# A change to a kernel

A Trainium2 kernel in raw Bass. Each change is traced through the code before it is run; then its result is given, and at the end why.

## The reference

~~~python
import jax, jax.numpy as jnp
from jax import lax
import numpy as np
D_MODEL = 2048
BATCH = 1
SEQ = 256
DEPTH = 1
N_HEADS = 16
HEAD_DIM = 128
ATTN_WIDTH = N_HEADS * HEAD_DIM
MOBA_BLOCK = 256
MOBA_TOPK = 3
Q_CHUNK = 64
CONV_WIDTH = 1024
CONV_KERNEL = 31
D_FF = 5632
LN_EPS = 1e-5
DN_ALPHA = (2 * DEPTH) ** 0.25
DN_BETA = (8 * DEPTH) ** -0.25
IN_SPLITS = [ATTN_WIDTH, ATTN_WIDTH, ATTN_WIDTH, 2 * CONV_WIDTH, D_MODEL, D_MODEL]
IN_COLS = sum(IN_SPLITS)
kernel_name = "moba_conformer_gated_hybrid_deepnorm"
def alibi_slopes():
    return jnp.asarray(np.array([2.0 ** (-8.0 * (h + 1) / N_HEADS) for h in range(N_HEADS)], dtype=np.float32))
def layer_norm(x, g, b):
    xf = x.astype(jnp.float32)
    mu = jnp.mean(xf, -1, keepdims=True)
    var = jnp.mean(jnp.square(xf - mu), -1, keepdims=True)
    return ((xf - mu) * lax.rsqrt(var + LN_EPS)).astype(x.dtype) * g + b
def swiglu(x, wg, wu, wd):
    return (jax.nn.silu(x @ wg) * (x @ wu)) @ wd
def moba_attention(q, k, v):
    B, H, S, Dh = q.shape
    L = MOBA_BLOCK
    nb = -(-S // L)
    pad = ((0, 0), (0, 0), (0, nb * L - S), (0, 0))
    kp = jnp.pad(k, pad)
    vp = jnp.pad(v, pad)
    k_blk = kp.reshape(B, H, nb, L, Dh)
    v_blk = vp.reshape(B, H, nb, L, Dh)
    k_mean = jnp.mean(k_blk.astype(jnp.float32), axis=3)
    q_blk = jnp.arange(S) // L
    gate = jnp.einsum('bhsd,bhnd->bhsn', q.astype(jnp.float32), k_mean)
    past = jnp.arange(nb)[None, :] < q_blk[:, None]
    gate = jnp.where(past, gate, -jnp.inf)
    n_sel = min(MOBA_TOPK, nb)
    _, sel_idx = lax.top_k(gate, n_sel)
    sel_valid = jnp.arange(n_sel)[None, :] < q_blk[:, None]
    scale = HEAD_DIM ** -0.5
    slopes = alibi_slopes()
    sl4 = slopes.reshape(1, H, 1, 1)
    sl5 = slopes.reshape(1, H, 1, 1, 1)
    bi = jnp.arange(B)[:, None, None, None]
    hi = jnp.arange(H)[None, :, None, None]
    def chunk(c):
        t0 = c * Q_CHUNK
        t = t0 + jnp.arange(Q_CHUNK)
        q_c = lax.dynamic_slice_in_dim(q, t0, Q_CHUNK, axis=2)
        idx_c = lax.dynamic_slice_in_dim(sel_idx, t0, Q_CHUNK, axis=2)
        val_c = lax.dynamic_slice_in_dim(sel_valid, t0, Q_CHUNK, axis=0)
        k_sel = k_blk[bi, hi, idx_c]
        v_sel = v_blk[bi, hi, idx_c]
        s_sel = idx_c[..., None] * L + jnp.arange(L)
        sc_sel = jnp.einsum('bhqd,bhqnld->bhqnl', q_c, k_sel).astype(jnp.float32) * scale
        sc_sel = sc_sel - sl5 * (t[:, None, None] - s_sel).astype(jnp.float32)
        sc_sel = jnp.where(val_c[:, :, None], sc_sel, -jnp.inf)
        own0 = (t0 // L) * L
        k_own = lax.dynamic_slice_in_dim(kp, own0, L, axis=2)
        v_own = lax.dynamic_slice_in_dim(vp, own0, L, axis=2)
        s_own = own0 + jnp.arange(L)
        sc_own = jnp.einsum('bhqd,bhld->bhql', q_c, k_own).astype(jnp.float32) * scale
        sc_own = sc_own - sl4 * (t[:, None] - s_own[None, :]).astype(jnp.float32)
        sc_own = jnp.where(s_own[None, :] <= t[:, None], sc_own, -jnp.inf)
        scores = jnp.concatenate([sc_sel.reshape(B, H, Q_CHUNK, n_sel * L), sc_own], axis=-1)
        p = jax.nn.softmax(scores, axis=-1)
        p_sel = p[..., :n_sel * L].reshape(B, H, Q_CHUNK, n_sel, L).astype(v.dtype)
        p_own = p[..., n_sel * L:].astype(v.dtype)
        return (jnp.einsum('bhqnl,bhqnld->bhqd', p_sel, v_sel)
                + jnp.einsum('bhql,bhld->bhqd', p_own, v_own))
    outs = lax.map(chunk, jnp.arange(S // Q_CHUNK))
    return outs.transpose(1, 2, 0, 3, 4).reshape(B, H, S, Dh)
def conformer_conv(u, w_dw, b_dw, ln_g, ln_b, w_pw2):
    a, g = jnp.split(u, 2, axis=-1)
    h = a * jax.nn.sigmoid(g)
    h = lax.conv_general_dilated(h, w_dw, window_strides=(1,), padding=[(CONV_KERNEL - 1, 0)],
                                 dimension_numbers=('NWC', 'WIO', 'NWC'),
                                 feature_group_count=CONV_WIDTH) + b_dw
    h = jax.nn.silu(layer_norm(h, ln_g, ln_b))
    return h @ w_pw2
def token_mixer(h, w_in, conv_dw, conv_db, conv_ln_g, conv_ln_b, w_conv_out, w_attn_out, w_out):
    B, S, _ = h.shape
    z = h @ w_in
    q, k, v, u, ga, gc = jnp.split(z, list(np.cumsum(IN_SPLITS)[:-1]), axis=-1)
    to_heads = lambda t: t.reshape(B, S, N_HEADS, HEAD_DIM).transpose(0, 2, 1, 3)
    o = moba_attention(to_heads(q), to_heads(k), to_heads(v))
    y_attn = o.transpose(0, 2, 1, 3).reshape(B, S, ATTN_WIDTH) @ w_attn_out
    y_conv = conformer_conv(u, conv_dw, conv_db, conv_ln_g, conv_ln_b, w_conv_out)
    merged = jax.nn.sigmoid(ga) * y_attn + jax.nn.sigmoid(gc) * y_conv
    return merged @ w_out
def setup_inputs(seed: int = 0) -> dict:
    key = jax.random.key(seed)
    ks = jax.random.split(key, 24)
    f32 = jnp.float32
    nrm = lambda k, shape, s: jax.random.normal(k, shape, f32) * s
    gain = lambda k, n: 1.0 + nrm(k, (DEPTH, n), 0.02)
    bias = lambda k, n: nrm(k, (DEPTH, n), 0.02)
    return {
        "x": jax.random.normal(ks[0], (BATCH, SEQ, D_MODEL), f32),
        "ln1_g": gain(ks[1], D_MODEL), "ln1_b": bias(ks[2], D_MODEL),
        "ffn1_wg": nrm(ks[3], (DEPTH, D_MODEL, D_FF), D_MODEL ** -0.5),
        "ffn1_wu": nrm(ks[4], (DEPTH, D_MODEL, D_FF), D_MODEL ** -0.5),
        "ffn1_wd": nrm(ks[5], (DEPTH, D_FF, D_MODEL), DN_BETA * D_FF ** -0.5),
        "w_in": nrm(ks[6], (DEPTH, D_MODEL, IN_COLS), D_MODEL ** -0.5),
        "conv_dw": nrm(ks[7], (DEPTH, CONV_KERNEL, 1, CONV_WIDTH), CONV_KERNEL ** -0.5),
        "conv_db": bias(ks[8], CONV_WIDTH),
        "conv_ln_g": gain(ks[9], CONV_WIDTH), "conv_ln_b": bias(ks[10], CONV_WIDTH),
        "w_conv_out": nrm(ks[11], (DEPTH, CONV_WIDTH, D_MODEL), DN_BETA * CONV_WIDTH ** -0.5),
        "w_attn_out": nrm(ks[12], (DEPTH, ATTN_WIDTH, D_MODEL), DN_BETA * ATTN_WIDTH ** -0.5),
        "w_out": nrm(ks[13], (DEPTH, D_MODEL, D_MODEL), DN_BETA * D_MODEL ** -0.5),
        "ln2_g": gain(ks[14], D_MODEL), "ln2_b": bias(ks[15], D_MODEL),
        "ffn2_wg": nrm(ks[16], (DEPTH, D_MODEL, D_FF), D_MODEL ** -0.5),
        "ffn2_wu": nrm(ks[17], (DEPTH, D_MODEL, D_FF), D_MODEL ** -0.5),
        "ffn2_wd": nrm(ks[18], (DEPTH, D_FF, D_MODEL), DN_BETA * D_FF ** -0.5),
        "ln3_g": gain(ks[19], D_MODEL), "ln3_b": bias(ks[20], D_MODEL),
    }
def reference(x, ln1_g, ln1_b, ffn1_wg, ffn1_wu, ffn1_wd, w_in, conv_dw, conv_db, conv_ln_g, conv_ln_b,
              w_conv_out, w_attn_out, w_out, ln2_g, ln2_b, ffn2_wg, ffn2_wu, ffn2_wd, ln3_g, ln3_b):
    h = x
    for l in range(DEPTH):
        h = layer_norm(DN_ALPHA * h + 0.5 * swiglu(h, ffn1_wg[l], ffn1_wu[l], ffn1_wd[l]), ln1_g[l], ln1_b[l])
        mix = token_mixer(h, w_in[l], conv_dw[l], conv_db[l], conv_ln_g[l], conv_ln_b[l],
                          w_conv_out[l], w_attn_out[l], w_out[l])
        h = layer_norm(DN_ALPHA * h + mix, ln2_g[l], ln2_b[l])
        h = layer_norm(DN_ALPHA * h + 0.5 * swiglu(h, ffn2_wg[l], ffn2_wu[l], ffn2_wd[l]), ln3_g[l], ln3_b[l])
    return h
_drawn_inputs = setup_inputs
def setup_inputs(seed=0):
    import zlib
    import numpy as np
    out = dict(_drawn_inputs(seed))
    spreads = {}
    factors = {'ln1_g': 2.681,
     'ln1_b': 2.69,
     'conv_db': 8.0,
     'conv_ln_g': 160.699,
     'conv_ln_b': 168.867,
     'ln2_g': 2.757,
     'ln2_b': 2.718,
     'ln3_g': 24.644,
     'ln3_b': 24.365}
    for name, (base, spread) in spreads.items():
        noise = np.random.default_rng([zlib.crc32(name.encode()), seed]).standard_normal(out[name].shape)
        drawn = base * np.exp(spread * noise) if base else spread * noise
        out[name] = __import__('jax').numpy.asarray(drawn.astype(out[name].dtype))
    for name, factor in factors.items():
        out[name] = (out[name] * factor).astype(out[name].dtype)
    return out
~~~

## The kernel

This version passes the check below. Parts that the changes do not touch are left out, as marked.

~~~python
from contextlib import ExitStack
import numpy as np
import concourse.bass as bass
from concourse import mybir
F32 = mybir.dt.float32
F32R = mybir.dt.float32r
ACT = mybir.ActivationFunctionType
ALU = mybir.AluOpType
AX_X = mybir.AxisListType.X
P = 128
D = 2048
T = 256
TT = T // P
FF = 5632
H = 16
DH = 128
# ... lines 17 to 22 left out
COLS = 512
UK = 2
# ... lines 25 to 31 stand in the diff
KF = FF // P
UF = KF // UK
KC = CC // P
UC = KC // UK
NFF = FF // COLS
ND = D // COLS
BLK = COLS // P
HG = 4
NG = H // HG
NORM_ORDER = ((0, 0), (0, 1), (1, 0), (1, 1), (0, 2), (0, 3), (1, 2), (1, 3))
SC = 3 * P
STEP = 32
QD = P // STEP
GK = 4
# ... lines 46 to 50 left out
A11, A21, A12, A22, S1, S2, S3, S4 = range(8)
BX, BY, BZ, BW = range(4)
# ... lines 53 to 78 stand in the diff
        self.at, self.first, self.load_at, self.row_no, self.sum_no, self.tail = {}, {}, {}, {}, {}, []
        self.order, self.freed, self.begin, self.rows_end = [], [], [], []
        n = rows = sums = 0
        for f in range(2):
# ... lines 83 to 85 left out
                self.load_at[f, 0, g] = len(self.order)
                self.load(f, "gu"[g // PIECES], 0, g % PIECES, n + g)
# ... lines 88 to 97 stand in the diff
                    else:
# ... lines 99 to 117 left out
    def slots(self):
        where, wait, count, seen = [], [], [], [0] * SLOTS
# ... lines 120 to 126 stand in the diff
                count.append(seen[x])
                free[x] = self.freed[k]
# ... lines 129 to 163 left out
    conv_in = Segment(None, 4 * UD, 4, 1)
# ... lines 165 to 171 left out
def build(nc, stream, groups, xT, x, ln, conv_ln, conv_w, conv_b, consts, out):
    conv_in, first_q, heads, gates, attn_out, conv_out, mix_out = segments()
    G = Groups()
# ... lines 175 to 178 left out
    with ctx:
# ... lines 180 to 194 left out
        res = place("res", [P, TT, D])
# ... lines 196 to 200 left out
        at = [x_at]
# ... lines 202 to 205 left out
        xF_hi = ffn("xF_hi", [P, 8, 2 * GK, P], F32R)
# ... lines 207 to 210 left out
        hT_hi = ffn("hT_hi", [P, 2 * BLK, T], F32R)
        hT_lo = ffn("hT_lo", [P, 2 * BLK, T], F32R)
# ... lines 213 to 216 left out
        c_sb = ffn("c_sb", [P, TT, COLS])
# ... lines 218 to 220 left out
        act_sb = place("act_sb", [P, TT, COLS])
        h_in = place("h_in", [P, TT, QD, BLK, STEP], at=act_at)
        ident = place("ident", [P, P])
        stats = place("stats", [P, TT, ND, 6])
        mv = place("mv", [P, TT, 2])
# ... lines 226 to 234 left out
        ln_gb = {0: place("ln1_gb", [P, 2, D], at=more_at)}
        ln_gb[2] = ln_gb[0]
        at = [hid_at]
# ... lines 238 to 255 left out
        ln_gb[1] = place("ln2_gb", [P, 2, D], at=x_at + 4 * S1 * 2 * GK * P)
# ... lines 257 to 260 left out
        acc = ctx.enter_context(nc.psum_tensor("acc", [P, 4, COLS], F32))
        tb = ctx.enter_context(nc.psum_tensor("tb", [P, 4, COLS], F32))
        def sem(name):
            return ctx.enter_context(nc.semaphore(name))
# ... lines 265 to 280 left out
        g_used = sem("g_used")
# ... lines 282 to 286 left out
        emptied = sem("emptied")
# ... lines 288 to 292 left out
        gated_ffn = sem("gated_ffn")
        upped = sem("upped")
        multiplied = sem("multiplied")
# ... lines 296 to 303 stand in the diff
        ident_loaded = sem("ident_loaded")
        gb_loaded = sem("gb_loaded")
# ... lines 306 to 310 left out
        var_ready = sem("var_ready")
        rstd_ready = sem("rstd_ready")
# ... lines 313 to 334 left out
        b_ln1 = 0
# ... lines 336 to 350 left out
        def wait_lo(engine, n):
            if n < HALVES:
                engine.wait_ge(half_lo, 2 * (n + 1))
            else:
# ... lines 355 to 366 stand in the diff
            n = ((A11, A12), (A21, A22))[t][p // 2]
            blocks = slice(GK * (p % 2), GK * (p % 2 + 1))
            return xF_hi[:, n, blocks], xF_lo[:, n, blocks]
        def source(f, b, name):
            return g_raw[slot_of[G.load_at[f, b, name]]]
        def row_banks(b, name):
# ... lines 373 to 380 stand in the diff
        bank_sets = (acc, tb)
        def f32(ap):
            return ap.bitcast(F32)
# ... lines 384 to 475 left out
        def _(act):
# ... lines 477 to 528 left out
            def silu(f, b):
                act.wait_ge(g_used, after_up(f, b))
                if ups(f, b):
                    act.wait_ge(h_lo, TT * ups(f, b))
                for t in range(TT):
# ... lines 534 to 540 stand in the diff
                    act.wait_ge(s_made, 4 * f + n + 1)
                    act.activation(xF_hi[:, s_n], raw_F[:, s_n], ACT.Copy).then_inc(x_hi, 1)
# ... lines 543 to 551 left out
            def split_loaded(f, b, name, load):
                loaded(G.load_at[f, b, load])
                split(f, b, name, load)
            def split_sum(f, b, name, load, total):
                act.wait_ge(t_ready, G.sum_no[f, b, total])
                split(f, b, name, load)
            def seed(f, b, name):
                j, c = rows_of(b)[name]
                if name == "D1" or (name == "D4" and b == 1):
                    if b > 1:
                        act.wait_ge(upped, TT * ((NFF - 1) * f + b - 1))
                    else:
                        act.wait_ge(multiplied, TT * ups(f, 0) + TT)
# ... lines 565 to 571 stand in the diff
                    act.wait_ge(ln_ready, 18)
                for t, bank in enumerate(row_banks(b, name)):
                    act.activation(bank, res[:, t, c * COLS:(c + 1) * COLS], ACT.Copy,
                                   scale=1.0 if j else ALPHA).then_inc(seeded, 1)
            def empty(f, b, name):
                j, c = rows_of(b)[name]
                act.wait_ge(g_used, G.at[f, b, name] + 1)
                for t, bank in enumerate(row_banks(b, name)):
                    act.activation(res[:, t, c * COLS:(c + 1) * COLS], bank, ACT.Copy).then_inc(emptied, 1)
            def fork(f, b, dst, src, behind):
# ... lines 582 to 588 stand in the diff
                X, Y, Z, W = (tb[:, bank] for bank in (BX, BY, BZ, BW))
                split_loaded(f, b, "P1", "qa")
# ... lines 591 to 611 left out
            def full_block(f, b):
# ... lines 613 to 644 left out
                split_loaded(f, b, "P2b", "gb")
                seed(f, b, "D4")
# ... lines 647 to 693 stand in the diff
            for q, blocks in enumerate((slice(0, 2), slice(2, 4), slice(4, 8))):
                act.wait_ge(x_loaded[q], 16)
                act.activation(xF_hi[:, A11:A21 + 1, blocks], x_stage[:, blocks].rearrange("p k (t n) -> p t k n", t=TT),
                               ACT.Copy).then_inc(x_hi, 1)
# ... lines 698 to 718 left out
            def conv_ahead(n):
                hi(conv_in, 0, *((0, 1, 2, 3), (4,), (5,), (6,), (7,))[n])
# ... lines 721 to 826 left out
        def _(dve):
            steps = [0]
            pieces_done = [0]
            def lo(seg, i, *units):
                for j in units:
                    dve.wait_ge(hi_ready, seg.unit(i, j) + 1)
                    s = seg.split(j)
                    dve.tensor_tensor(w_lo[:, s], raw[:, seg.raw(j)], f32(w_hi[:, s]),
                                      ALU.subtract).then_inc(lo_ready, 1)
# ... lines 836 to 840 left out
            def block_lo(dst, hi_part, bank, done):
                dve.wait_ge(lhs_hi, done)
                dve.tensor_tensor(dst, tb[:, bank].rearrange("p (b n) -> p b n", b=BLK), f32(hi_part),
                                  ALU.subtract).then_inc(lhs_lo, 1)
# ... lines 845 to 856 left out
            def lo_group(f, b, name, load):
                g_lo_of(G.at[f, b, name], source(f, b, load))
# ... lines 859 to 878 left out
            def up_rows(f, b, t):
                bank, n = ((BZ, 2), (BW, 3))[t]
                behind = ("P3b", "P5b")[t] if is_full(b) else ("P3", "u3")[t]
                dve.wait_ge(forked, forks(f, b, n))
                dve.wait_ge(g_used, G.at[f, b, behind] + 1)
                dve.tensor_tensor(c_sb[:, t], bank_sets[b % 2][:, bank], c_sb[:, t], ALU.subtract).then_inc(upped, 1)
            def hidden_lo(f, b):
                for t in range(TT):
                    dve.wait_ge(h_hi, TT * ups(f, b) + t + 1)
                    dve.tensor_tensor(by_step(hT_lo, b, t), h_in[:, t], f32(by_step(hT_hi, b, t)),
                                      ALU.subtract).then_inc(h_lo, 1)
            def half_sums_before(f, b):
                qa, ra, ua = (source(f, b, name) for name in ("qa", "ra", "ua"))
                load_done(f, b, "ra")
                split_done(f, b, "P1")
                add(qa, qa, ra)
                load_done(f, b, "ua")
                dve.wait_ge(t_ready, G.sum_no[f, b, "T1"])
                add(ra, ra, ua)
            def second_half_sum(f, b):
                qa = source(f, b, "qa")
                split_done(f, b, "P5")
                add(qa, qa, source(f, b, "ua"))
            def fourth_half_sum(f, b):
                qa = source(f, b, "qa")
                split_done(f, b, "P6")
                load_done(f, b, "ga")
                add(qa, qa, source(f, b, "ga"))
# ... lines 907 to 928 left out
            def full_block(f, b):
# ... lines 930 to 961 left out
                up_rows(f, b, 0)
                lo_group(f, b, "P2b", "gb")
# ... lines 964 to 1014 stand in the diff
                    x11, x21 = (x_stage[:, 0:2 * GK, t * P:(t + 1) * P] for t in range(TT))
                    x12, x22 = (x_stage[:, 2 * GK:4 * GK, t * P:(t + 1) * P] for t in range(TT))
# ... lines 1017 to 1038 left out
                        else:
                            factor_lo(f, m)
# ... lines 1041 to 1049 stand in the diff
                dve.scalar_tensor_tensor(out=res[:, t, cols], in0=res[:, t, cols], scalar=ALPHA, in1=acc[:, t],
                                         op0=ALU.mult, op1=ALU.add).then_inc(acc_out[0], 1)
# ... lines 1052 to 1054 left out
            def finish_stats(t, last, groups):
                dve.wait_ge(ln_step, step(last))
# ... lines 1057 to 1063 stand in the diff
                pieces_done[0] += len(pieces)
# ... lines 1065 to 1071 stand in the diff
                    dve.wait_ge(ln_step, mark)
                    dve.scalar_tensor_tensor(out=res[:, t, cols], in0=act_sb[:, p % 2], scalar=rstd[:, t],
                                             in1=gb[:, 1, cols], op0=ALU.mult, op1=ALU.add).then_inc(ln_ready, 1)
            last_cols = slice((ND - 1) * COLS, D)
            def norm(n, b0, ahead, last_rows, dst):
                gb = ln_gb[n]
                def piece_lo(m):
                    t, p = NORM_ORDER[m]
                    hi_part, lo_part = dst(p, t)
# ... lines 1081 to 1091 stand in the diff
                dve.wait_ge(rstd_ready, rs[0] + 2)
# ... lines 1093 to 1103 left out
                ahead(4)
                norm_pieces(1, (3,), gb)
# ... lines 1106 to 1122 stand in the diff
                return row_stats(t, ND - 1, last_cols, use)
            rs = [0]
            def rows_before(seg, i, u0, ahead, between):
                cols = bass.ds(COLS * (i - 1), COLS)
# ... lines 1127 to 1134 left out
            for q, blocks in enumerate((slice(0, 2), slice(2, 4), slice(4, 8))):
# ... lines 1136 to 1138 left out
                for h in ((0,), (1,), (2, 3))[q]:
                    two = slice(2 * (h % 2), 2 * (h % 2) + 2)
                    dve.wait_ge(half_hi, h + 1)
                    dve.tensor_tensor(g_lo[:, h // 2, two], g_raw[slot_of[h // 2]][:, two],
                                      f32(g_hi[:, h // 2, two]), ALU.subtract).then_inc(half_lo, 1)
            for p in (2, 3):
                for t in range(TT):
                    dve.wait_ge(x_hi, 3 + 2 * (p - 2) + t + 1)
                    dve.tensor_tensor(piece(p, t)[1], x_stage[:, GK * p:GK * (p + 1), t * P:(t + 1) * P],
# ... lines 1148 to 1159 stand in the diff
                    tile_full(conv_in, 0, c, last, t)
                    dve.tensor_tensor(act_sb[:, t], act_sb[:, t], acc[:, 2 + t], ALU.mult).then_inc(acc_out[1], 1)
# ... lines 1162 to 1289 left out
            with dve.Fori(1, ND) as i:
                rows_before(mix_out, i, u0_mix, lambda: lo(mix_out, i, 0, 1, 2, 3), lambda: None)
# ... lines 1292 to 1323 stand in the diff
            def add_from_hbm(f, b, onto, name, ready):
                k = G.load_at[f, b, name]
# ... lines 1326 to 1332 stand in the diff
                    hidden_out(f, b)
# ... lines 1334 to 1348 left out
        def _(pe):
# ... lines 1350 to 1379 left out
            def rows_out(seg, u0, x, behind_last, tail):
                g = groups_of(seg.n)
                with pe.Fori(1, ND) as i:
                    chunk(seg, i - 1, 0, seg.n, 0, x, i + (u0 - 1), groups=g[-tail:])
                    chunk(seg, i, 0, seg.n, 0, x, i + u0, groups=g[:-tail])
                chunk(seg, ND - 1, 0, seg.n, 0, x, u0 + ND - 1, groups=[range(g[-tail][0], seg.n)], after=behind_last)
# ... lines 1386 to 1400 left out
            def product_group(f, b, name, bank, factor, half=0, begin=False):
                n = G.at[f, b, name]
                wait_lo(pe, n)
                for blk in range(GK):
                    mm = mm3(bank, xF_hi[:, factor, GK * half + blk], xF_lo[:, factor, GK * half + blk], n, blk,
                             begin and blk == 0, blk == GK - 1)
                mm.then_inc(g_used, 1)
# ... lines 1408 to 1438 left out
            def wait_fork(f, b, n):
                pe.wait_ge(forked, forks(f, b, n))
            def wait_empty(f, b, name):
                pe.wait_ge(emptied, TT * (G.row_no[f, b, name] + 1))
            def down_tile(n, bank, j, t, begin, end, after={}):
                for blk in range(GK):
                    cols = slice(t * P, (t + 1) * P)
# ... lines 1446 to 1453 stand in the diff
                n, (j, c) = G.at[f, b, name], rows_of(b)[name]
                wait_lo(pe, n)
                pe.wait_ge(h_lo, TT * ups(f, j) + TT)
                for t, bank in enumerate(row_banks(b, name)):
                    pe.wait_ge(seeded, TT * G.row_no[f, b, name] + t + 1)
                    mm = down_tile(n, bank, j, t, False, True)
                mm.then_inc(g_used, 1)
            def first_block(f):
                b = 1
                X, Y, Z, W = (tb[:, bank] for bank in (BX, BY, BZ, BW))
# ... lines 1464 to 1479 left out
            def full_block(f, b):
# ... lines 1481 to 1501 left out
                product_group(f, b, "P2a", Y, A12, 0)
# ... lines 1503 to 1555 stand in the diff
            def ffn(f, ready, after, behind):
                plain_half(f, 0, ready, after)
                if f:
                    pe.wait_ge(acc_out[1], 2 * u1_end)
                plain_half(f, 1, {}, {})
                pe.wait_ge(x_lo, 11 + 4 * f)
# ... lines 1562 to 1570 stand in the diff
                pe.wait_ge(ln_ready, r0 + n + 1)
# ... lines 1572 to 1591 left out
            def turn_conv(n):
                for t in range(TT):
                    pe.wait_ge(acc_out[1], 2 * n + t + 1)
                    if n == 1:
# ... lines 1596 to 1601 stand in the diff
            chunk(conv_in, 0, 3 * UD, UD, 1, xT, 1)
# ... lines 1603 to 1725 left out
~~~

## The check

Each version is built for the chip and then run in the instruction-level simulator with its race detector on. The run must end, and the outputs must be finite and agree with the reference within bounds. A version can fail by a data race, a semaphore race, a deadlock, NaN or inf, wrong values, a read of memory that it has not written, or a refusal by the build. The simulator fills memory that was never written with NaN and refuses most reads of bytes that still belong to an earlier tile. The race detector takes semaphore waits and drains, with what follows from them, as order. Queue order serves between TensorE's matmuls and transposes, except in the row-tile case below; on another engine it does not order a compute instruction's write after an earlier compute instruction's read, whatever the distance. It also counts as data races, when nothing orders them, two engines on one PSUM bank and 32-partition quadrant, reads included; two matmuls from different row tiles of one tiling mode into one bank and quadrant; and two Pool instructions in which different Q7 cores both read or both write the same 16 partitions, the cores being counted from each operand's start partition. A wait on an engine's compute instruction covers its earlier compute instructions. Most reads of SBUF or PSUM bytes last written under another tensor's name are refused, padding included.

## Change 1, to the kernel above

~~~diff
--- before.py
+++ after.py
@@ -25,7 +25,7 @@
 UNIT = UK * COLS
 RAW = 4
 SPLIT = 8
-SPLIT0 = 4
+SPLIT0 = 2
 GROUP = 4
 KD = D // P
 UD = KD // UK
@@ -53,26 +53,25 @@
 FULL = ("P1a", "P1b", "D1", "D2", "P5a", "P5b", "P6a", "P3a", "P6b", "P3b", "P7a", "P7b", "D3", "P4a", "P2a", "P2b",
         "D4", "P4b")
 FIRST = ("P1", "P5", "P2", "u1", "P6", "u3", "P7", "P3", "g1", "D3", "P4", "g3", "D4")
-LAST = ("P1", "D1", "P5", "P2", "u1", "P6", "u3", "P7", "P3", "g1", "P4", "g3")
 HALF_SOURCE = {"P1": "qa", "P5": "qa", "P6": "qa", "P4": "qa", "P7": "ra", "P3": "ua", "P2": "ga", "u1": "rb", "u3": "ub",
                "g1": "qb", "g3": "gb"}
 FULL_LOADS = {"qa": "P4a", "qb": "P4b", "ra": "P7a", "D1": "D1", "ua": "P3a", "D2": "D2", "rb": "P7b", "ub": "P3b",
               "D3": "D3", "gb": "P2b", "ga": "P2a", "D4": "D4"}
 FIRST_LOADS = {"qa": "P4", "ra": "P7", "ua": "P3", "ga": "u3", "rb": "u1", "ub": "u3", "qb": "g1", "D3": "D3", "gb": "g3",
                "D4": "D4"}
-LAST_LOADS = {"qa": "P4", "ra": "P7", "D1": "D1", "ua": "P3", "ga": "u3", "rb": "u1", "ub": "u3", "qb": "g1", "gb": "g3"}
 WEIGHTS = {"qa": ("g", 0), "qb": ("g", 1), "ga": ("g", 2), "gb": ("g", 3), "ra": ("u", 0), "rb": ("u", 1), "ua": ("u", 2),
            "ub": ("u", 3)}
 FULL_SUMS = ("T1a", "T3a", "T2a", "T2b", "T4b")
 HALF_SUMS = ("T1", "T3", "T2", "T4")
-TAIL = ((8, 3), (9, 0), (9, 1), (9, 2), (10, 0), (10, 1), (10, 2), (9, 3), (10, 3))
+TAIL = ((9, 0), (9, 1), (10, 0), (10, 1), (10, 2), (10, 3))
+TAIL_SEEDS = ((0, 0), (0, 1), (1, 0), (1, 1), (2, 0), (3, 0), (2, 1), (3, 1))
 def is_full(b):
-    return 2 <= b < NFF - 1
+    return 2 <= b < NFF
 def rows_of(b):
     if b == 1:
         return {"D3": (0, 0), "D4": (0, 1)}
     if b == NFF - 1:
-        return {"D1": (b - 2, 2)}
+        return {"D1": (b - 2, 2), "D2": (b - 2, 3), "D3": (b - 1, 2), "D4": (b - 1, 3)}
     return {"D1": (b - 2, 2), "D2": (b - 2, 3), "D3": (b - 1, 0), "D4": (b - 1, 1)}
 class Groups:
     def __init__(self):
@@ -88,10 +87,10 @@
             n += PLAIN
             for b in range(1, NFF):
                 self.first[f, b] = n
-                groups = FIRST if b == 1 else LAST if b == NFF - 1 else FULL
+                groups = FIRST if b == 1 else FULL
                 for g, name in enumerate(groups):
                     self.at[f, b, name] = n + g
-                for name, last in (FIRST_LOADS if b == 1 else LAST_LOADS if b == NFF - 1 else FULL_LOADS).items():
+                for name, last in (FIRST_LOADS if b == 1 else FULL_LOADS).items():
                     self.load_at[f, b, name] = len(self.order)
                     if name in WEIGHTS:
                         self.load(f, WEIGHTS[name][0], b, WEIGHTS[name][1], self.at[f, b, last])
@@ -120,7 +119,7 @@
         for f in range(2):
             free = {x: n - SLOTS for n, x in enumerate((4, 5, 0, 1, 2, 3) if f else (0, 1, 4, 5, 2, 3))}
             for k in range(self.begin[f][1], self.begin[f + 1][1]):
-                x = min(free, key=lambda y: free[y])
+                x = min((4, 5) if not f and k >= self.begin[1][1] - 2 else free, key=lambda y: free[y])
                 where.append(x)
                 wait.append(free[x] if free[x] >= 0 else None)
                 seen[x] += 1
@@ -296,8 +295,10 @@
         squared = sem("squared")
         h_hi = sem("h_hi")
         h_lo = sem("h_lo")
-        rows_done = sem("rows_done")
-        row0_full = sem("row0_full")
+        rows_full = sem("rows_full")
+        tail_seeded = sem("tail_seeded")
+        tail_out = sem("tail_out")
+        h_turned = sem("h_turned")
         hid_out = [sem(f"hid_out{t}") for t in range(TT)]
         hid_in = [sem(f"hid_in{t}") for t in range(TT)]
         res_loaded = sem("res_loaded")
@@ -355,12 +356,12 @@
                 engine.wait_ge(g_lo_ready, lo_count(n))
         def ups(f, b):
             return NFF * f + b
-        def rows_count(f, c):
-            return TT * (ND * f + c + 1)
         def forks(f, b, n):
             return 4 * ((NFF - 1) * f + b - 1) + n + 1
         def fulls(f, b):
-            return 16 * ((NFF - 3) * f + b - 1)
+            return 16 * ((NFF - 2) * f + b - 1)
+        def trips(f, b):
+            return (NFF - 1) * f + b
         def after_up(f, b):
             return G.tail[f] if b == NFF - 1 else G.first[f, b + 1]
         def piece(p, t):
@@ -373,8 +374,13 @@
             z = name in ("D1", "D4")
             banks = bank_sets[(b - 1) % 2]
             return [banks[:, bank] for bank in ((BZ, BW) if z else (BX, BY))]
-        def tail_banks(c):
-            return [(tb, tb, acc, acc)[c][:, 2 * (0, 1, 0, 1)[c] + t] for t in range(TT)]
+        def tail_bank(c, t):
+            return (tb if c < 2 else acc)[:, 2 * t + c % 2]
+        def last_turn(t):
+            return acc[:, (BY, BX)[t]].rearrange("p (b n) -> p b n", b=BLK)
+        def last_hidden(tensor, t):
+            n = BLK * ((NFF - 1) % 2)
+            return tensor[:, n:n + BLK, t * P:(t + 1) * P]
         def by_step(tensor, b, t):
             n = BLK * (b % 2)
             return tensor[:, n:n + BLK, t * P:(t + 1) * P].rearrange("p b (a n) -> p a b n", a=QD)
@@ -534,7 +540,7 @@
                     act.activation(act_sb[:, t], bank_sets[b % 2][:, t if b == 0 else (BY, BX)[t]], ACT.Silu).then_inc(gated_ffn, 1)
             def hidden_hi(f, b):
                 for t in range(TT):
-                    act.wait_ge(hid_in[t], 16 * QD * (ups(f, b) + 1))
+                    act.wait_ge(hid_in[t], 16 * QD * (trips(f, b) + 1))
                     act.activation(by_step(hT_hi, b, t), h_in[:, t], ACT.Copy).then_inc(h_hi, 1)
             def factors_hi(f):
                 for n, s_n in enumerate((S1, S3, S2, S4)):
@@ -565,7 +571,7 @@
                 elif name == "D2" or b == 1:
                     act.wait_ge(gated_ffn, TT * ups(f, b - 1) + TT)
                 else:
-                    act.wait_ge(emptied, TT * (G.row_no[f, b, {"D3": "D2", "D4": "D1"}[name]] + 1))
+                    act.wait_ge(emptied, TT * (G.row_no[f, b, "D1" if name == "D4" and b < NFF - 1 else "D2"] + 1))
                 if j == 0 and f == 0:
                     act.wait_ge(res_loaded, 16)
                 if j == 0 and f == 1:
@@ -582,7 +588,7 @@
                 act.wait_ge(g_used, G.at[f, b, behind] + 1)
                 act.activation(dst, src, ACT.Copy).then_inc(forked, 1)
             def save(f, b, t, behind):
-                act.wait_ge(hid_out[t], 16 * ups(f, b))
+                act.wait_ge(hid_out[t], 16 * trips(f, b))
                 fork(f, b, c_sb[:, t], bank_sets[b % 2][:, BX], behind)
             def first_block(f):
                 b = 1
@@ -647,47 +653,48 @@
                 split_loaded(f, b, "D4", "D4")
                 empty(f, b, "D3")
                 split_sum(f, b, "P4b", "qb", "T4b")
-            def last_block(f):
+            def silu_last(f, t):
                 b = NFF - 1
-                X, Y, Z, W = (acc[:, bank] for bank in (BX, BY, BZ, BW))
-                split_loaded(f, b, "P1", "qa")
-                seed(f, b, "D1")
-                split_loaded(f, b, "D1", "D1")
-                empty(f, b - 1, "D4")
-                split_sum(f, b, "P5", "qa", "T1")
-                silu(f, b - 1)
-                split_loaded(f, b, "P2", "ga")
-                fork(f, b, Y, X, "P1")
-                split_loaded(f, b, "u1", "rb")
-                empty(f, b, "D1")
-                split_sum(f, b, "P6", "qa", "T2")
-                act.wait_ge(emptied, TT * (G.row_no[f, b - 1, "D4"] + 1))
-                fork(f, b, Z, W, "P5")
-                split_loaded(f, b, "u3", "ub")
-                split_sum(f, b, "P7", "ra", "T3")
-                split_loaded(f, b, "P3", "ua")
-                save(f, b, 0, "P6")
-                split_loaded(f, b, "g1", "qb")
-                hidden_hi(f, b - 1)
-                split_sum(f, b, "P4", "qa", "T4")
-                save(f, b, 1, "P7")
-                split_loaded(f, b, "g3", "gb")
+                act.wait_ge(g_used, G.at[f, b, ("P2b", "P4b")[t]] + 1)
+                act.wait_ge(h_lo, TT * ups(f, b))
+                act.activation(act_sb[:, t], bank_sets[b % 2][:, (BY, BX)[t]], ACT.Silu).then_inc(gated_ffn, 1)
+            def hidden_hi_last(f):
+                for t in range(TT):
+                    act.wait_ge(h_turned, TT * f + t + 1)
+                    act.activation(last_hidden(hT_hi, t), last_turn(t), ACT.Copy).then_inc(h_hi, 1)
+            def seed_last(f, first, last):
+                for c, t in TAIL_SEEDS[first:last]:
+                    act.activation(tail_bank(c, t), res[:, t, c * COLS:(c + 1) * COLS], ACT.Copy).then_inc(tail_seeded, 1)
             def tail(f):
                 b = NFF - 1
-                for g in range(len(TAIL)):
+                def split_tail(g):
                     k = G.load_at[f, "tail", g]
                     loaded(k)
                     g_split(G.tail[f] + g, g_raw[slot_of[k]])
-                    if g == 2:
-                        silu(f, b)
-                    if g == 4:
-                        hidden_hi(f, b)
+                silu_last(f, 0)
+                split_tail(0)
+                split_tail(1)
+                empty(f, b, "D4")
+                act.wait_ge(emptied, TT * G.rows_end[f])
+                seed_last(f, 0, 4)
+                split_tail(2)
+                silu_last(f, 1)
+                split_tail(3)
+                hidden_hi_last(f)
+                split_tail(4)
+                act.wait_ge(h_lo, TT * ups(f, b) + TT)
+                act.wait_ge(upped, TT * ((NFF - 1) * f + b))
+                seed_last(f, 4, 8)
+                split_tail(5)
+                if f == 0:
+                    act.wait_ge(var_ready, 1)
+                    for c in (2, 3):
+                        act.activation(res[:, 0, c * COLS:(c + 1) * COLS], tail_bank(c, 0), ACT.Copy).then_inc(tail_out, 1)
             def ffn(f):
                 plain_block_rest(f)
                 first_block(f)
-                for b in range(2, NFF - 1):
+                for b in range(2, NFF):
                     full_block(f, b)
-                last_block(f)
                 tail(f)
             def loads_before(k):
                 return slot_count[k] - sum(slot_of[h] == slot_of[k] for h in range(HALVES))
@@ -964,51 +971,35 @@
                 lo_group(f, b, "D4", "D4")
                 up_rows(f, b, 1)
                 lo_group(f, b, "P4b", "qb")
-            def last_block(f):
+            def gate_last(f, t):
                 b = NFF - 1
-                lo_group(f, b, "P1", "qa")
-                lo_group(f, b, "D1", "D1")
-                half_sums_before(f, b)
-                lo_group(f, b, "P5", "qa")
-                second_half_sum(f, b)
-                gate_rows(f, b - 1)
-                lo_group(f, b, "P2", "ga")
-                lo_group(f, b, "u1", "rb")
-                lo_group(f, b, "P6", "qa")
-                fourth_half_sum(f, b)
-                lo_group(f, b, "u3", "ub")
-                lo_group(f, b, "P7", "ra")
-                lo_group(f, b, "P3", "ua")
-                lo_group(f, b, "g1", "qb")
-                hidden_lo(f, b - 1)
-                lo_group(f, b, "P4", "qa")
-                up_rows(f, b, 0)
-                lo_group(f, b, "g3", "gb")
-                up_rows(f, b, 1)
-            def rows_out(f, c):
-                cols = slice(c * COLS, (c + 1) * COLS)
-                dve.wait_ge(g_used, G.tail[f] + TAIL.index((NFF - 1, c)) + 1)
-                for t in range(TT):
-                    add_to_rows(f, c, t)
-                for t in range(TT):
-                    dve.wait_ge(rows_done, rows_count(f, c) - TT + t + 1)
-                    dve.bn_stats(stats[:, t, c], res[:, t, cols])
-            def add_to_rows(f, c, t):
-                cols = slice(c * COLS, (c + 1) * COLS)
-                dve.wait_ge(emptied, TT * G.rows_end[f])
-                dve.tensor_tensor(res[:, t, cols], res[:, t, cols], tail_banks(c)[t], ALU.add).then_inc(rows_done, 1)
+                dve.wait_ge(gated_ffn, TT * ups(f, b) + t + 1)
+                dve.wait_ge(upped, TT * ((NFF - 1) * f + b - 1) + t + 1)
+                dve.scalar_tensor_tensor(out=act_sb[:, t], in0=act_sb[:, t], scalar=0.5, in1=c_sb[:, t],
+                                         op0=ALU.mult, op1=ALU.mult).then_inc(multiplied, 1)
+            def hidden_lo_last(f):
+                for t in range(TT):
+                    dve.wait_ge(h_hi, TT * ups(f, NFF - 1) + t + 1)
+                    dve.tensor_tensor(last_hidden(hT_lo, t), last_turn(t), f32(last_hidden(hT_hi, t)),
+                                      ALU.subtract).then_inc(h_lo, 1)
             def tail(f):
-                b = NFF - 1
-                for g in range(len(TAIL)):
+                def lo_tail(g):
                     g_lo_of(G.tail[f] + g, g_raw[slot_of[G.load_at[f, "tail", g]]])
-                    if g == 2:
-                        gate_rows(f, b)
-                    if g == 4:
-                        hidden_lo(f, b)
-                for c in range(ND - 1):
-                    if f == 0 and c == ND - 2:
-                        lo(conv_in, 0, 0, 1)
-                    rows_out(f, c)
+                gate_last(f, 0)
+                lo_tail(0)
+                lo_tail(1)
+                lo_tail(2)
+                gate_last(f, 1)
+                lo_tail(3)
+                hidden_lo_last(f)
+                lo_tail(4)
+                lo_tail(5)
+            def stats_last(f, t, c):
+                if t == 0:
+                    dve.wait_ge(rows_full, ND * f + c + 1)
+                else:
+                    dve.wait_ge(g_used, G.tail[f] + 2 + c + 1)
+                return dve.bn_stats(stats[:, t, c], tail_bank(c, t))
             def factor_sum(f, n):
                 m = 4 * f
                 if f == 0:
@@ -1041,9 +1032,8 @@
             def ffn(f):
                 plain_block_rest(f)
                 first_block(f)
-                for b in range(2, NFF - 1):
+                for b in range(2, NFF):
                     full_block(f, b)
-                last_block(f)
                 tail(f)
             def add_rows(t, cols, seg, i, uses):
                 tile_full(seg, i, 0, seg.n - 1, t)
@@ -1057,7 +1047,7 @@
                 done = step(dve.bn_aggr(mv[:, t], stats[:, t, 0:groups].rearrange("p a b -> p (a b)")))
                 dve.wait_ge(ln_step, done)
                 dve.tensor_scalar(var_eps[:, t], mv[:, t, 1:2], EPS, None, ALU.add).then_inc(var_ready, 1)
-            def norm_pieces(t, pieces, gb):
+            def norm_pieces(t, pieces, gb, source=None):
                 marks = []
                 if pieces_done[0]:
                     dve.wait_ge(ln_ready, pieces_done[0])
@@ -1065,7 +1055,8 @@
                 for p in pieces:
                     cols = slice(p * COLS, (p + 1) * COLS)
                     marks.append(step(dve.scalar_tensor_tensor(
-                        out=act_sb[:, p % 2], in0=res[:, t, cols], scalar=mv[:, t, 0:1], in1=gb[:, 0, cols],
+                        out=act_sb[:, p % 2], in0=source(p, t) if source else res[:, t, cols], scalar=mv[:, t, 0:1],
+                        in1=gb[:, 0, cols],
                         op0=ALU.subtract, op1=ALU.mult)))
                 for p, mark in zip(pieces, marks):
                     cols = slice(p * COLS, (p + 1) * COLS)
@@ -1081,11 +1072,9 @@
                     block_lo(lo_part, hi_part, 2 * t + p % 2, b0 + m + 1)
                 ahead(0)
                 finish_stats(0, last_rows(0), ND)
-                ahead(5)
                 dve.wait_ge(gb_loaded, 32 * (n + 1))
                 dve.wait_ge(rstd_ready, rs[0] + 1)
                 norm_pieces(0, (0, 1), gb)
-                ahead(6)
                 piece_lo(0)
                 finish_stats(1, last_rows(1), ND)
                 piece_lo(1)
@@ -1106,17 +1095,6 @@
                 piece_lo(6)
                 piece_lo(7)
                 rs[0] += 2
-            def ffn_last_rows(f):
-                def last_rows(t):
-                    c = ND - 1
-                    if t == 0:
-                        dve.wait_ge(row0_full, f + 1)
-                    else:
-                        dve.wait_ge(g_used, G.tail[f] + len(TAIL))
-                    add_to_rows(f, c, t)
-                    dve.wait_ge(rows_done, rows_count(f, c) - TT + t + 1)
-                    return dve.bn_stats(stats[:, t, c], res[:, t, last_cols])
-                return last_rows
             def mix_last_rows(t):
                 use = u0_mix + ND - 1
                 add_rows(t, last_cols, mix_out, ND - 1, use)
@@ -1148,12 +1126,48 @@
                                       f32(piece(p, t)[0]), ALU.subtract).then_inc(x_lo, 1)
                 g_lo_of(p, g_raw[slot_of[p]])
             ffn(0)
-            def conv_ahead(n):
-                lo(conv_in, 0, *((), (4,), (5,), (6,), (7,), (2,), (3,))[n])
+            def norm_first(gb):
+                def piece_lo(m):
+                    t, p = NORM_ORDER[m]
+                    hi_part, lo_part = to_xT(p, t)
+                    block_lo(lo_part, hi_part, 2 * t + p % 2, b_ln1 + m + 1)
+                last = [stats_last(0, 0, c) for c in range(ND)][-1]
+                finish_stats(0, last, ND)
+                dve.wait_ge(gb_loaded, 32)
+                dve.wait_ge(rstd_ready, rs[0] + 1)
+                norm_pieces(0, (0, 1), gb, tail_bank)
+                lo(conv_in, 0, 0, 1)
+                stats_last(0, 1, 0)
+                stats_last(0, 1, 1)
+                stats_last(0, 1, 2)
+                piece_lo(0)
+                lo(conv_in, 0, 2)
+                piece_lo(1)
+                finish_stats(1, stats_last(0, 1, 3), ND)
+                lo(conv_in, 0, 3)
+                dve.wait_ge(rstd_ready, rs[0] + 2)
+                norm_pieces(1, (0,), gb, tail_bank)
+                norm_pieces(1, (1,), gb, tail_bank)
+                piece_lo(2)
+                dve.wait_ge(tail_out, 2)
+                norm_pieces(0, (2,), gb)
+                piece_lo(3)
+                lo(conv_in, 0, 4)
+                norm_pieces(0, (3,), gb)
+                piece_lo(4)
+                lo(conv_in, 0, 5)
+                norm_pieces(1, (2,), gb, tail_bank)
+                piece_lo(5)
+                lo(conv_in, 0, 6)
+                norm_pieces(1, (3,), gb, tail_bank)
+                lo(conv_in, 0, 7)
+                piece_lo(6)
+                piece_lo(7)
+                rs[0] += 2
             def to_xT(p, t):
                 blocks, cols = slice(BLK * p, BLK * (p + 1)), slice(t * P, (t + 1) * P)
                 return xT_hi[:, blocks, cols], xT_lo[:, blocks, cols]
-            norm(0, b_ln1, conv_ahead, ffn_last_rows(0), to_xT)
+            norm_first(ln_gb[0])
             def conv_value(c, last, use):
                 for t in range(TT):
                     dve.wait_ge(acc_out[0], 2 * use + t + 1)
@@ -1292,32 +1306,35 @@
                 lo(mix_out, i, 4, 5, 6, 7)
             n2, k2 = G.first[1, 0], G.load_at[1, 0, 0]
             def up_ahead(n):
-                for g in ((0, 1), (2,), (), (3,), (), (), ())[n]:
+                for g in ((0, 1), (2,), (), (3,), ())[n]:
                     g_lo_of(n2 + g, g_raw[slot_of[k2 + g]])
             norm(1, b_ln2, up_ahead, mix_last_rows, piece)
             ffn(1)
-            last_rows = ffn_last_rows(1)
-            finish_stats(0, last_rows(0), ND)
+            gb = ln_gb[2]
+            finish_stats(0, [stats_last(1, 0, c) for c in range(ND)][-1], ND)
             dve.wait_ge(gb_loaded, 96)
             dve.wait_ge(rstd_ready, rs[0] + 1)
-            norm_pieces(0, (0, 1), ln_gb[2])
-            finish_stats(1, last_rows(1), ND)
-            norm_pieces(0, (2, 3), ln_gb[2])
+            norm_pieces(0, (0, 1), gb, tail_bank)
+            stats_last(1, 1, 0)
+            norm_pieces(0, (2, 3), gb, tail_bank)
+            stats_last(1, 1, 1)
+            stats_last(1, 1, 2)
+            finish_stats(1, stats_last(1, 1, 3), ND)
             dve.wait_ge(rstd_ready, rs[0] + 2)
-            norm_pieces(1, (0, 1), ln_gb[2])
-            norm_pieces(1, (2, 3), ln_gb[2])
+            norm_pieces(1, (0, 1), gb, tail_bank)
+            norm_pieces(1, (2, 3), gb, tail_bank)
         @block.gpsimd
         def _(pool):
             nc.gpsimd.memset(minus_half[:], -0.5).then_inc(half_ready, 1)
             pool.wait_ge(half_ready, 1)
             def hidden_out(f, b):
                 for t in range(TT):
-                    pool.wait_ge(squared, TT * ups(f, b) + t + 1)
+                    pool.wait_ge(squared, TT * trips(f, b) + t + 1)
                     pool.dma_start(bounce[t].rearrange("a p c b n -> (a p) (c b n)"),
                                  h_sq[:, t].rearrange("p c b n -> p (c b n)")).then_inc(hid_out[t], 16)
             def hidden_in(f, b):
                 for t in range(TT):
-                    pool.wait_ge(hid_out[t], 16 * (ups(f, b) + 1))
+                    pool.wait_ge(hid_out[t], 16 * (trips(f, b) + 1))
                     for c in range(QD):
                         pool.dma_start(h_in[STEP * c:STEP * (c + 1), t].rearrange("p a b n -> p a (b n)"),
                                      bounce[t, :, :, c].rearrange("a p b n -> p a (b n)")).then_inc(hid_in[t], 16)
@@ -1326,7 +1343,7 @@
                 pool.dma_start(out=source(f, b, onto)[:].rearrange("p k n -> p (k n)"), in_=groups[k],
                                accum_op=ALU.add).then_inc(ready, 16)
             def round_trips(f):
-                for b in range(NFF):
+                for b in range(NFF - 1):
                     if is_full(b + 1):
                         pool.wait_ge(g_lo_ready, lo_count(G.at[f, b + 1, "P1b"]))
                         add_from_hbm(f, b + 1, "qb", "rb", t1b_ready)
@@ -1446,8 +1463,6 @@
                     mm = mm3(bank, hT_hi[:, BLK * (j % 2) + blk, cols], hT_lo[:, BLK * (j % 2) + blk, cols], n, blk,
                              begin and blk == 0, end and blk == GK - 1)
                     if blk in after:
-                        if blk == GK - 1:
-                            mm.then_inc(g_used, 1)
                         after[blk]()
                 return mm
             def row_group(f, b, name):
@@ -1503,53 +1518,36 @@
                 product_group(f, b, "P2b", Y, A12, 1)
                 row_group(f, b, "D4")
                 product_group(f, b, "P4b", X, A22, 1)
-            def last_block(f):
-                b = NFF - 1
-                X, Y, Z, W = (acc[:, bank] for bank in (BX, BY, BZ, BW))
-                wait_empty(f, b - 1, "D3")
-                product_group(f, b, "P1", X, A11, begin=True)
-                row_group(f, b, "D1")
-                wait_empty(f, b - 1, "D4")
-                product_group(f, b, "P5", W, S1, begin=True)
-                wait_fork(f, b, 0)
-                product_group(f, b, "P2", Y, A12)
-                wait_fork(f, b, 1)
-                plain_group(f, b, "u1", (Z, W), 1)
-                product_group(f, b, "P6", X, S2)
-                plain_group(f, b, "u3", (Z, W), 3)
-                wait_fork(f, b, 2)
-                product_group(f, b, "P7", X, S3)
-                product_group(f, b, "P3", Z, S4)
-                plain_group(f, b, "g1", (Y, X), 1, lambda: wait_fork(f, b, 3))
-                product_group(f, b, "P4", X, A22)
-                plain_group(f, b, "g3", (Y, X), 3)
+            def turn_hidden(f, t):
+                pe.wait_ge(ident_loaded, 16)
+                pe.wait_ge(multiplied, TT * ups(f, NFF - 1) + t + 1)
+                for n in range(BLK):
+                    mm = pe.transpose(last_turn(t)[:, n], act_sb[:, t, n * P:(n + 1) * P], ident[:])
+                mm.then_inc(h_turned, 1)
             def tail(f, behind):
                 n, b = G.tail[f], NFF - 1
-                pe.wait_ge(upped, TT * ((NFF - 1) * f + b))
-                for g, (j, c) in enumerate(TAIL[:-2]):
-                    wait_lo(pe, n + g)
-                    if (j, c) == (b - 1, 0):
-                        pe.wait_ge(gated_ffn, TT * ups(f, b - 1) + TT)
-                    if (j, c) == (b - 1, 1):
-                        wait_empty(f, b, "D1")
-                    if (j, c) == (b - 1, 2):
-                        pe.wait_ge(gated_ffn, TT * ups(f, b) + TT)
-                    if (j, c) == (b, 0):
-                        pe.wait_ge(h_lo, TT * ups(f, b) + TT)
-                    for t, bank in enumerate(tail_banks(c)):
-                        mm = down_tile(n + g, bank, j, t, g < 4, j == b)
-                    mm.then_inc(g_used, 1)
-                m = n + len(TAIL) - 2
-                bank0, bank1 = tail_banks(ND - 1)
-                wait_lo(pe, m)
-                down_tile(m, bank0, b - 1, 0, False, False)
-                wait_lo(pe, m + 1)
-                down_tile(m + 1, bank0, b, 0, False, True).then_inc(row0_full, 1)
-                down_tile(m, bank1, b - 1, 1, False, False).then_inc(g_used, 1)
-                if behind:
-                    down_tile(m + 1, bank1, b, 1, False, True, {1: behind[0], GK - 1: behind[1]})
-                else:
-                    down_tile(m + 1, bank1, b, 1, False, True).then_inc(g_used, 1)
+                for c in range(2):
+                    wait_lo(pe, n + c)
+                    for t in range(TT):
+                        pe.wait_ge(tail_seeded, len(TAIL_SEEDS) * f + TAIL_SEEDS.index((c, t)) + 1)
+                        mm = down_tile(n + c, tail_bank(c, t), b - 1, t, False, False)
+                        if t == 1:
+                            mm.then_inc(g_used, 1)
+                        if c == 0:
+                            turn_hidden(f, t)
+                pe.wait_ge(h_lo, TT * ups(f, b) + TT)
+                m = n + 2
+                for t in range(TT):
+                    for c in range(ND):
+                        if t == 0:
+                            wait_lo(pe, m + c)
+                        if c >= 2:
+                            pe.wait_ge(tail_seeded, len(TAIL_SEEDS) * f + TAIL_SEEDS.index((c, t)) + 1)
+                        if t == 1 and c == ND - 1 and behind:
+                            behind[0]()
+                            down_tile(m + c, tail_bank(c, t), b, t, False, True, {1: behind[1]}).then_inc(g_used, 1)
+                        else:
+                            down_tile(m + c, tail_bank(c, t), b, t, False, True).then_inc(g_used if t else rows_full, 1)
             def fill(bank):
                 pe.matmul(bank, xF_hi[:, 0, 0], xF_hi[:, 0, 0:GK].rearrange("p k n -> p (k n)"), start=True, stop=True,
                           skip_group_check=True)
@@ -1562,9 +1560,8 @@
                 fill(tb[:, BY])
                 fill(tb[:, BZ])
                 first_block(f)
-                for b in range(2, NFF - 1):
+                for b in range(2, NFF):
                     full_block(f, b)
-                last_block(f)
                 tail(f, behind)
             def turn_piece(n, r0, b0):
                 t, p = NORM_ORDER[n]
@@ -1596,6 +1593,7 @@
                         pe.wait_ge(ch_ready, t + 1)
                     turn_act(t, t)
             after, ready = turns_behind(0, b_ln1)
+            pe.wait_ge(tail_out, 2)
             chunk(conv_in, 0, 0, UD, 0, xT, u0_conv, after=after, ready=ready)
             chunk(conv_in, 0, UD, UD, 1, xT, 0)
             chunk(conv_in, 0, 2 * UD, UD, 0, xT, u0_conv + 1, after={(3, 0): lambda: turn_conv(0)})
~~~

### Trace

Step 1. Hunks in diff order.
- `SPLIT0` goes 4 to 2. `LAST` and `LAST_LOADS` go. `TAIL` becomes six groups, `TAIL_SEEDS` is new, `is_full` covers b = 2..10, and `rows_of(10)` gains D2, D3, D4.
- `Groups` treats block 10 as `FULL`. `slots` pins the last two loads of f=0 to slots 4, 5.
- Semaphores `rows_full`, `tail_seeded`, `tail_out`, `h_turned` replace `rows_done`, `row0_full`.
- `fulls` uses NFF-2, `trips` is new, and `tail_bank`, `last_turn`, `last_hidden` are new views of tb, acc, hT.
- ACT: `hidden_hi`, `seed`, `save` waits change; `last_block` is removed; `silu_last`, `hidden_hi_last`, `seed_last` and a new `tail` appear.
- DVE: `gate_last`, `hidden_lo_last`, `stats_last`, `norm_first`, and `norm_pieces` with a PSUM source.
- Pool: ten round trips per f, counted by `trips`.
- PE: `turn_hidden`, new `tail`, `down_tile` without its inner increment, and a `tail_out` wait before conv_in.

Step 2. Row coverage. Block 10 computes (8,2), (8,3), (9,2), (9,3). Block 9 ends with (8,0), (8,1). The tail gives (9,0), (9,1) and (10,0..3). Every (j,c) is present once, so the sums are complete provided each seed survives.

Step 3. Counters across f. Full blocks per f are 2..10, which is nine = NFF-2, so `fulls(1,2)` = 16*(9+1) = 160, following nine increments (144) and one more. Round trips run b = 0..9, ten per f; `trips(1,0)` = 10, so `hid_in` waits 16*4*11, the eleventh trip. `gate_rows` is left out, so whether it waits on `hid_out` by `ups` cannot be seen.

Step 4. Seeds in block 10. D3 takes column 2 after D1 and banks BX, BY of tb after D2: `emptied` up to D2's row covers both. D4 takes column 3, written by D2's `empty`, and the wait now names D2 for b = 10. Both read finished res data. The row numbering itself is left out.

Step 5. Tail banks. `tail_bank(c,t)`: tb0, tb1 for (0,0), (1,0); tb2, tb3 for (0,1), (1,1); acc0, acc1 for (2,0), (3,0); acc2, acc3 for (2,1), (3,1). Block 10's products sit in acc (10 % 2 = 0). Its rows sit in tb. First four seeds: `act.wait_ge(emptied, TT * G.rows_end[f])` frees all tb banks. Last four: `h_lo` at TT*ups+TT frees acc0, acc1, and `upped` at TT*((NFF-1)*f+b) frees acc2, acc3. No engine conflict here.

Step 6. Last hidden block. `silu_last(0)` reads acc1 after P2b, the last product into Y; `silu_last(1)` reads acc0 after P4b, the last into X. Does act_sb still hold h_in data in use? The wait on `h_lo` at TT*ups(f,10) closes block 9's readers. `gate_last` waits `gated_ffn` and `upped`, then `multiplied` releases `turn_hidden`. The transposes write acc1 (t=0) and acc0 (t=1), whose ACT readers finished before `multiplied`. `last_hidden` starts at block 0 of hT, the slot of j = 8, whose matmuls precede `h_turned` on PE; j = 9 sits at block 4 and survives. Layout [feature, block, token] agrees with `by_step`.

Step 7. Group counting. The c = 0, 1 groups increment `g_used` at t = 1, then the four t = 1 tiles increment: six, equal to len(TAIL). t = 0 increments `rows_full` four times per f, matching `ND * f + c + 1`. Groups n+2..n+5 all stay live through t = 0, and RING = 4 holds exactly four; `lo_tail(5)` needs only group n+1 released. No cycle.

Step 8. `behind` in the last tile for f = 0. `behind[0]()` appears to be a turn needing normalised piece 0. Its producer `norm_pieces(0,(0,1))` needs `rows_full` = 4, already reached, and not the last `g_used`. `finish_stats(1,...)` comes after `piece_lo(1)`, whose transpose sits inside the last tile and waits only on earlier pieces. The list behind these calls is left out; the printed lines form no cycle.

Step 9. conv_in over acc. `pe.wait_ge(tail_out, 2)` comes after ACT copied acc0 and acc1. ACT's reads start after `var_ready` 1, hence after DVE's statistics on those banks. acc2 and acc3 are read by `norm_pieces(1,(2,))` and `(3,)`; the chunk into them follows a chunk over half the units of the same xT, and the readiness waits in `turns_behind` are left out. Nothing printed shows a race.

Step 10. Do the seeded matmuls actually add? `down_tile(m + c, tail_bank(c, t), b, t, False, True)` passes begin False, so every tail matmul is without the first flag. The Trainium skill's PSUM page says such a matmul adds where the written bit is set and overwrites where it is clear, and that ACT or DVE writes do not change the bits. So the state of each bank matters:
- tb0..tb3: last PE users are 512-column row matmuls without begin, in banks where products earlier set all columns. Bits set; seeds survive.
- acc2, acc3: last users are products into Z, W, 512 columns wide. Bits set.
- acc1: last user is `turn_hidden(f, 0)`, and acc0 `turn_hidden(f, 1)`: `for n in range(BLK): mm = pe.transpose(last_turn(t)[:, n], ...)`.

Step 11. Trace the bits of acc1 by hand. All 128 partitions are written, so all four quadrants are covered. The transpose must overwrite rather than add to the gate product still in the bank, so it carries the first flag. That flag clears the bits of the whole 2 KiB bank, not only those of the addressed columns.
- n=0: clear all, set columns 0..127.
- n=1: clear all, set 128..255.
- n=2: clear all, set 256..383.
- n=3: clear all, set 384..511.
The transposed data stays readable, so `hidden_hi_last` and `hidden_lo_last` are right. Then `seed_last(f, 4, 8)` writes res columns 1024..1535 to acc0 and 1536..2047 to acc1, bits untouched. The first matmul of group (10,2), t=0 finds 0..383 clear and overwrites the seed there; later ones add to that. Only 384..511 keep the seed.

Step 12. Does anything re-set the bits between? PE's stream after `turn_hidden` is group (9,1) into tb1 and tb3, the `h_lo` wait, then c = 0, 1 into tb0, tb1, then acc0. No `fill` on acc0 or acc1 stands there, although `ffn` does `fill(tb[:, BY])` and `fill(tb[:, BZ])` before forks into those banks. So for tokens 0..127, columns 1024..1407 and 1536..1919 lose the residual and the sums of blocks 0..9.

Step 13. Effect: the values stay finite, as the overwriting product is finite. The row statistics and the normalised row of t = 0 are wrong in FFN 0 and again in FFN 1, far outside any bound.

Step 14. Weighing. Waits and banks on the printed lines are ordered, and operands are legal (fp32 transpose to PSUM, DVE with one PSUM tensor input). The fault of steps 10 to 12 holds on every schedule; it rests on the transpose clearing the bank's bits as the flag does. Left-out lines (`gate_rows`, `turns_behind`, the slot table) could hide a hang or race, with no printed sign of one. The forecast is a finished run with finite, wrong output.

Verdict before the run: it gives wrong values (chance of passing: 27 in 100).

### Result

The version gave wrong values.

~~~text
output 0 (1, 256, 2048): relative error 7.015e-01 (under 2e-2 is asked for); farthest at (0, 48, 1065): 4.625548839569092 for 114.59122467041016
~~~

## Trying a fix

Steps 10 to 12 found this. The farthest element, (0, 48, 1065), is token 48 of t = 0 and column 1065: `tail_bank(2, 0)`, acc bank 0, bank column 41, inside the cleared 0..383. The 4.6255 against 114.591 fits a lost seed. The bits must be set again between `hidden_lo_last` and `seed_last(f, 4, 8)`.

~~~diff
--- before.py
+++ after.py
@@ -661,5 +661,5 @@
             def hidden_hi_last(f):
                 for t in range(TT):
-                    act.wait_ge(h_turned, TT * f + t + 1)
+                    act.wait_ge(h_turned, (TT + 1) * f + t + 1)
                     act.activation(last_hidden(hT_hi, t), last_turn(t), ACT.Copy).then_inc(h_hi, 1)
             def seed_last(f, first, last):
@@ -685,4 +685,5 @@
                 act.wait_ge(h_lo, TT * ups(f, b) + TT)
                 act.wait_ge(upped, TT * ((NFF - 1) * f + b))
+                act.wait_ge(h_turned, (TT + 1) * (f + 1))
                 seed_last(f, 4, 8)
                 split_tail(5)
@@ -1537,4 +1538,8 @@
                             turn_hidden(f, t)
                 pe.wait_ge(h_lo, TT * ups(f, b) + TT)
+                for bank in (BX, BY):
+                    mm = pe.matmul(acc[:, bank], hT_hi[:, 0, 0:P], hT_hi[:, 0:2].rearrange("p k n -> p (k n)"),
+                                   start=True, stop=True, skip_group_check=True)
+                mm.then_inc(h_turned, 1)
                 m = n + 2
                 for t in range(TT):
~~~

A 512-column matmul with the first flag sets every bit of acc banks 0 and 1 after `h_lo` shows their readers done, and ACT seeds only after it. Its operands are blocks of `hT_hi` that later tail matmuls read anyway. `h_turned` now rises three times per FFN, which both waits count. PE reaches the new matmuls without needing the last four seeds, so no cycle arises. A hidden second value fault in left-out lines is the main risk. Chance of passing: 88 in 100.

The patched version passed the check.

The run bears out that the lost seeds in acc banks 0 and 1 were the fault. The three hunks were tested only together, and the patched version was not run on a chip. The patch cures the fault and keeps the seeded tail. It adds two matmuls per FFN, and ACT's last four seeds now wait for PE to finish group (9, 1). Starting the first matmul of those two tiles and adding `res` afterwards, before the statistics, should also serve, but it was not run.

## Why change 1 failed

The deciding rule is the PSUM page's of the Trainium skill: a starting matmul or fp32 transpose clears the written bits of its whole bank on the quadrants it writes and then sets those of its own columns, ACT and DVE writes set none, and a matmul that does not start overwrites where a bit is clear. That the fp32 transpose starts is inferred, as its flag is not printed. By the page a chip would lose the seed too. The earlier kernel began its tail with `g < 4` and let DVE add `res` afterwards, with no seed in PSUM.

The trace in hindsight. Steps 10 to 12 decided it and hold. One side remark is false: step 9 says that the chunk before the one into acc2 and acc3 runs over half the units of xT. `UD = KD // UK` is 8 units of two blocks, which is all 16 blocks of xT. That makes its order argument stronger and does not touch the verdict. The transpose's first flag in steps 10 and 11 was inferred from the need to overwrite, as the builder's default is not printed; the results fit it. The doubts on `gate_rows`, `turns_behind` and the slot table, left open in steps 3, 8, 9 and 14, rested on left-out lines; the patched version leaves those lines as they were and passed the check.

To carry over. When ACT or DVE seeds a PSUM bank for matmuls that do not start, find the last TensorE writes into that bank: several narrow starting fp32 transposes into the same bank and quadrants leave only the last one's columns marked written, so the rest of the seed is overwritten.
